# A change to a kernel

A Trainium2 kernel in raw Bass. Each change is traced through the code before it is run; then its result is given, and at the end why.

## The inputs

From the reference program:

~~~python
D_MODEL = 2048
BATCH = 1
SEQ = 256
DEPTH = 1
N_META = 16
BLOCK = 128
PAD = BLOCK - N_META
MIX_W = D_MODEL
GROUP_W = MIX_W // 4
SSM_W = GROUP_W
SSM_H = 16
SSM_G = SSM_W // SSM_H
SSM_P = 64
ML_HEADS = 4
ML_DH = GROUP_W // ML_HEADS
ML_CONV = 4
FX_HEADS = 4
FX_DH = GROUP_W // FX_HEADS
POOL_WINDOWS = (2, 4, 8, 16)
POOL_GW = GROUP_W // len(POOL_WINDOWS)
D_FF = 4 * D_MODEL
EPS = 1e-6
NEG = -1e30
IN_SPLIT = (SSM_W, GROUP_W, GROUP_W, GROUP_W, GROUP_W, ML_HEADS, ML_HEADS, GROUP_W, GROUP_W, GROUP_W, FX_HEADS, GROUP_W)
IN_COLS = sum(IN_SPLIT)
F32 = jnp.float32
_first_inputs = first_inputs
_narrow_inputs = first_inputs
DEPTH_2 = 2
MLA_HEADS = 8
MLA_NOPE_DIM = 128
MLA_ROPE_DIM = 64
MLA_V_DIM = 128
Q_LORA_RANK = 512
KV_LORA_RANK = 256
MLA_WIDTH = MLA_HEADS * MLA_V_DIM
RET_HEADS = 8
RET_QK_DIM = 128
RET_V_DIM = 128
RET_WIDTH = RET_HEADS * RET_V_DIM
RET_CHUNK = 128
MIX_WIDTH = MLA_WIDTH + RET_WIDTH
D_FF_2 = 4 * D_MODEL
Q_BLOCK = 128
def setup_inputs(seed=0):
    out = dict(first_inputs(seed))
    for name, value in second_inputs(seed + 1).items():
        if name != "x":
            out[name + "_2"] = value
    return out
def setup_inputs(seed=0):
    import zlib
    import numpy as np
    out = dict(_drawn_inputs(seed))
    spreads = {}
    factors = {'attn_norm_2': 8.0,
     'q_norm_2': 8.0,
     'kv_norm_2': 8.0,
     'w_uq_2': 4.157,
     'beta_attn_2': 64.0,
     'beta_ret_2': 8.0,
     'mlp_norm_2': 8.0,
     'final_norm_2': 7.726}
    for name, (base, spread) in spreads.items():
        noise = np.random.default_rng([zlib.crc32(name.encode()), seed]).standard_normal(out[name].shape)
        drawn = base * np.exp(spread * noise) if base else spread * noise
        out[name] = __import__('jax').numpy.asarray(drawn.astype(out[name].dtype))
    for name, factor in factors.items():
        out[name] = (out[name] * factor).astype(out[name].dtype)
    return out
~~~

## The kernel

This version passes the check below. Parts that the changes do not touch are left out, as marked.

~~~python
import math
from contextlib import ExitStack
import numpy as np
import concourse.bass as bass
from concourse import mybir
F32 = mybir.dt.float32
F32R = mybir.dt.float32r
I32 = mybir.dt.int32
ALU = mybir.AluOpType
ACT = mybir.ActivationFunctionType
AX = mybir.AxisListType
P = 128
D = 2048
KD = D // P
CHUNKS = D // 512
SEQ = 256
RT = SEQ // P
META = 16
L = META + SEQ
FF = 4 * D
EPS = 1e-6
# ... lines 22 to 30 left out
SSM_G, SSM_H, SSM_P = 32, 16, 64
ST = SSM_G * SSM_P // P
UT = SSM_G * SSM_H // P
# ... lines 34 to 36 left out
DEPTH2 = 2
# ... lines 38 to 43 left out
ROPE_BASE = 10000.0
LOG_GAMMA = [math.log1p(-2.0 ** (-5 - h)) for h in range(HEADS2)]
V_PRE_MIX, V_PRE_FFN, V_LAM_RE, V_LAM_IM, V_LOG_DT, V_D, V_GLU_B, V_CONV, V_ML_G, V_POOL = (
    0, 16, 32, 48, 64, 80, 84, 92, 124, 128)
# ... lines 48 to 55 stand in the diff
    tri = np.where(s <= t, 0.0, NEG)
    zero = np.zeros((P, P))
    select = np.zeros((P, HEADS1, P))
    for h in range(HEADS1):
# ... lines 60 to 63 left out
    parts = dict(
        ident=np.eye(P),
        eps=np.full((P, 1), EPS),
# ... lines 67 to 73 left out
    at, place = 0, {}
# ... lines 75 to 79 left out
STAGES = dict(
    first_norm=dict(ss=1, rsr=1, xn=2, tr=KD, trhi=KD, xt=KD), w_in1=dict(quad=10, tile=18, evA=36),
# ... lines 82 to 88 left out
U_STAGE, GATE_STAGE = 0, 1
# ... lines 90 to 100 left out
def column_groups():
    out, panel, done, ev = {}, 0, 0, 0
# ... lines 103 to 133 left out
    def stage(self, name):
        at = {}
        for k, steps in STAGES[name].items():
            n = self.n[k]
            at[k] = n
            self.n[k] = n + steps
        if "done" in at:
            at["chunks"], at["end"] = STAGES[name]["done"] + 1, 4 * self.n["quad"]
        return at
    def peek(self, name):
        n = dict(self.n)
        at = self.stage(name)
# ... lines 146 to 152 left out
def build(nc, A, out, place, n_const):
    with ExitStack() as ctx:
        def sb(name, shape, dtype=F32):
            return ctx.enter_context(nc.sbuf_tensor(name, shape, dtype))
        raw = sb("raw", [P, 4, 2048])
        whi = sb("whi", [P, 2, 2048], F32R)
        wlo = sb("wlo", [P, 2, 2048], F32R)
        xT_at = -(-nc.sbuf_base // 32) * 32
        xT1 = sb("xT", [P, KD, 2, L], F32R)
# ... lines 162 to 164 left out
        stage = sb("stage", [P, 4, 2 * SEQ], F32R)
        under_xT = nc.alloc_sbuf_tensor_at("under_xT", [P, 4096], F32, offset=xT_at + 4 * KD // 2 * 2 * SEQ)
        under_stage = nc.alloc_sbuf_tensor_at("under_stage", [P, 4 * 2 * SEQ], F32, offset=stage_at)
        x = sb("x", [P, RT, D])
        big = sb("big", [P, 16384])
# ... lines 170 to 172 left out
        cst = sb("cst", [P, n_const])
        cols = sb("cols", [P, V_ALL])
        def layer_cols(layer):
            return cols[:, V_LAYER + layer * V_PER_LAYER:V_LAYER + (layer + 1) * V_PER_LAYER]
        ss = sb("ss", [P, 24])
        ss_parts = ss[:, 16:24]
        rs = sb("rs", [P, 16])
        R_ATTN, R_Q, R_KV, R_MLA, R_FFN, R_POST = 0, 2, 4, 6, 8, 10
        ps = ctx.enter_context(nc.psum_tensor("ps", [P, 8, 512], F32))
# ... lines 182 to 184 left out
        ident = const("ident")
        eps = const("eps")
        select = const("select").rearrange("p (h n) -> p h n", h=HEADS1)
        def carve(mem, at, *shape):
            n = int(np.prod(shape))
            v = mem[:, at:at + n]
            if len(shape) == 2:
                return v.rearrange("p (a b) -> p a b", a=shape[0])
            if len(shape) == 3:
                return v.rearrange("p (a b c) -> p a b c", a=shape[0], b=shape[1])
            return v
        hT = carve(big, 0, FF // P, SEQ)
        pT = carve(big, 0, 36, L)
        WORK = 36 * L
        bur, bui, st1, st2, st3, st4 = [carve(big, WORK + 2 * L * i, 2, L) for i in range(2, 8)]
        prm = carve(big, WORK + 16 * L, 15, ST)
# ... lines 201 to 203 left out
        zb = carve(big, WORK + 1024, 2, ST, 32)
# ... lines 205 to 222 left out
        gcol = carve(flat_x, 11 * L + 1028, 24)
        em = carve(flat_x, 11 * L + 1052, RT, HEADS1)
        hst = carve(flat_x, 11 * L + 1060, 8)
# ... lines 226 to 239 stand in the diff
        proj = carve(big, 0, RT, W_IN2)
        qn = carve(big, RT * W_IN2, RT, HEADS2, DN + DR)
        HW = RT * W_IN2 + RT * 1536
        qkT = carve(big, HW, 512)
        soft = carve(big, HW + 512, 2, 384)
        prob = carve(big, HW + 1280, 384)
# ... lines 246 to 259 left out
        meanvar = carve(small, 2016, 2 * HEADS2, 2)
        up_lo = sb("up_lo", [P, 2, SEQ])
        flat_up = up_lo[:, :, :].rearrange("p a n -> p (a n)")
# ... lines 263 to 276 stand in the diff
            return ps[0:rows, bank, at:at + n]
        def chunk_done(at, i):
            return (sig["pan"], at["end"]) if i == at["chunks"] - 1 else (sig["done"], at["done"] + i + 1)
        @block.sync
        def _(sp):
            st = Steps()
            def quad(Q, src, view, first=False):
                for u in range(4):
                    if not first:
                        sp.wait_ge(sig["lo"], 4 * Q + u - 3)
                    sp.dma_start(view(raw[:, u, :]), src(u)).then_inc(sig[f"raw{u}"], 16)
# ... lines 288 to 290 left out
                return lambda slot: slot[:, 0:k * width].rearrange("p (k n) -> p k n", k=k)
            def square(w, rows0, c0):
                return w[rows0:rows0 + 512, c0].rearrange("(k p) n -> p k n", p=P)
# ... lines 294 to 306 stand in the diff
                quad(Q + q, lambda u: w[u % 2 * 1024:u % 2 * 1024 + 1024, c0 + u // 2 * 256:c0 + u // 2 * 256 + 256].rearrange(
                    "(k p) n -> p k n", p=P), tiled(8, 256), first)
            st.stage("first_norm")
            Q = st.stage("w_in1")["quad"]
            group(U_STAGE, first=True)
            with nc.allow_non_contiguous_dma(reason="vectors and small blocks"):
                for c, part in enumerate(("re", "im")):
                    b = A[f"ssm_b_{part}"].rearrange("o g p h -> (o g p) h").rearrange("(j q) h -> q j h", q=P)
                    sp.dma_start(load_b[:, c, :, :], b).then_inc(sig["ld_ssm"], 16)
                    cc = A[f"ssm_c_{part}"].rearrange("o g h p -> (o g h) p").rearrange("(a q) p -> q a p", q=P)
                    for d in range(2):
                        sp.dma_start(load_c[:, c, :, 64 * d:64 * d + 64], cc).then_inc(sig["ld_ssm"], 16)
                first = P + 1
                sp.dma_start(cst[:, first:n_const], A["constants"][:, first:n_const]).then_inc(sig["ld_cst2"], 16)
                sp.dma_start(pool_w, A["pool_w"].rearrange("o g c d -> c (o g) d")).then_inc(sig["ld_pw"], 16)
# ... lines 322 to 406 left out
        def _(pe):
            st = Steps()
            mm, tr = pe.matmul, pe.transpose
# ... lines 410 to 436 left out
            def keep_busy(n, bank=0):
                for _ in range(n):
                    mm(psum(bank, P), ident, ident, start=True, stop=True)
# ... lines 440 to 454 left out
            def up(norm_at, even=0, between=None, chunk=None):
# ... lines 456 to 458 left out
                def group(Q, g4, bank, wait_tiles, first=False, between=None):
                    for u in range(4):
                        pe.wait_ge(sig["hi"], 4 * Q + u + 1)
                        for j in range(4):
# ... lines 463 to 466 left out
                            for kk in range(4):
                                k = 4 * u + kk
                                c = kk * 512 + j * P
                                if first and chunk and j == 0 and kk % 2 == 0:
                                    pe.wait_ge(sig["xt"], norm_at["xt"] + k // 2 + 1)
# ... lines 472 to 486 left out
                group(Q, at["upd"], even, False, first=True, between=between)
                group(Q + 1, at["upd"] + 4, odd, False)
                with pe.Fori(1, 8) as i:
# ... lines 490 to 523 stand in the diff
                            if first and pair == j == 0:
                                pe.wait_ge(sig["xt"], norm_at["xt"] + k + 1)
                            hi = whi[:, u % 2, c:c + P]
                            mm(psum(j, L), hi, xT1[:, k, 0, :], start=k == 0, stop=False)
                            mm(psum(j, L), hi, xT1[:, k, 1, :], start=False, stop=False)
                    def low(j):
                        if j == 0:
                            need_panel(Q + q, u)
                        for kk in range(8):
                            k, c = 8 * half + kk, kk * 256 + j * P
                            last = mm(psum(j, L), wlo[:, u % 2, c:c + P], xT1[:, k, 0, :], start=False, stop=k == KD - 1)
                        if half and j == 0:
# ... lines 536 to 541 stand in the diff
                                pe.wait_ge(sig["evG"], len(GATES))
                            before = tiles_before(q) + 2 * pair + j - 1
                            if before > 0:
                                pe.wait_ge(sig["evA"], before)
# ... lines 546 to 557 stand in the diff
                    if u + 1 in after:
                        after[u + 1]()
            def gates():
                for u in range(4):
                    pe.wait_ge(sig["hi"], 4 * (Q + GATE_STAGE) + u + 1)
                    if u == 0:
                        pe.wait_ge(sig["evA"], 3)
                    for kk in range(4):
                        k, hi = 4 * u + kk, whi[:, u % 2, kk * P:(kk + 1) * P]
# ... lines 567 to 573 left out
            def c_blocks():
                pe.wait_ge(sig["xt"], norm_at["xt"] + KD)
# ... lines 576 to 580 left out
            def b_blocks():
# ... lines 582 to 619 left out
                    pe.wait_ge(sig["evA"], tiles_before(4))
# ... lines 621 to 638 left out
                    pe.wait_ge(sig["evA"], tiles_before(4) + 2)
                else:
                    pe.wait_ge(sig["evA"], tiles_before(5))
# ... lines 642 to 658 left out
                    pe.wait_ge(sig["evA"], tiles_before(LAST))
# ... lines 660 to 718 left out
            def glu_panel(n, j):
# ... lines 720 to 725 left out
                for part in range(2):
                    for kk in range(4):
                        c = kk * 256 + part * P
                        hi, lo = whi[:, s, c:c + P], wlo[:, s, c:c + P]
# ... lines 730 to 1104 left out
        def _(act):
            st = Steps()
            fn = act.activation
            def split(Q, u, width, used=True):
                act.wait_ge(sig[f"raw{u}"], 16 * (Q + 1))
                if used:
                    act.wait_ge(sig["pan"], 4 * Q + u - 1)
                act.copy(whi[:, u % 2, 0:width], raw[:, u, 0:width]).then_inc(sig["hi"], 1)
            def quad(Q, width, then={}, begun=0):
                for u in range(4):
                    if u >= begun:
                        split(Q, u, width)
                    if u + 1 in then:
                        then[u + 1]()
# ... lines 1119 to 1127 left out
            def norm(name, gains, at_big, col, bank_of=lambda b: 4 + b % 4):
                at = st.stage(name)
                def square(r):
                    fn(big[:, at_big + r * D:at_big + (r + 1) * D], x[:, r, :], ACT.Square,
                       accum_out=ss[:, col + r:col + r + 1])
# ... lines 1133 to 1140 left out
            def up(then, extra={}, even=0):
                odd = 4 - even
                at = st.stage("up")
                Q, t0, u0 = at["quad"], at["tile"], at["upd"]
                def tiles(g, bank, first=False):
                    for j in range(4):
                        if j < 3:
                            act.wait_ge(sig["tile"], t0 + 3 * g + j + 1)
                        else:
                            act.wait_ge(sig["pan"], 4 * Q + 4 * g + 4)
                        if j >= 2 or not first:
                            act.wait_ge(sig["upd"], u0 + 4 * g + j - 1)
                        act.copy(up_lo[:, j % 2, :], psum(bank + j, SEQ, at=SEQ)).then_inc(sig["uph"], 1)
# ... lines 1154 to 1159 left out
            def square_chunks(r, chunks, scale, done=None, to=junk):
                for i, n in enumerate(chunks):
                    if done is not None:
                        act.wait_ge(*chunk_done(done, len(chunks) * r + i))
                    fn(to[:, r, n * 512:(n + 1) * 512], psum(mix_bank(r, n)), ACT.Square, scale=scale,
                       accum_out=ss_parts[:, 4 * r + n:4 * r + n + 1]).then_inc(sig["sq"], 1)
            def post(at, scale):
                for r in range(RT):
                    square_chunks(r, (2, 3), scale(r), at)
                    act.wait_ge(sig["ssum"], at["ssum"] + r + 1)
                    fn(rs[:, R_POST + r:R_POST + r + 1], ss[:, R_POST + r:R_POST + r + 1], ACT.Sqrt, scale=1.0 / D,
# ... lines 1171 to 1205 stand in the diff
            w_in = at
            def tiles(q, pair):
                n = tiles_before(q) // 2 + pair
                for j in range(2):
                    if j == 0:
                        act.wait_ge(sig["tile"], w_in["tile"] + n + 1)
                    else:
                        act.wait_ge(sig["pan"], 4 * (w_in["quad"] + q) + 2 * pair + 2)
                    act.copy(pT[:, PROJECTED[q][1] + 2 * pair + j, :], psum(j, L)).then_inc(sig["evA"], 1)
            def gate_tiles():
                act.wait_ge(sig["pan"], 4 * (Q + GATE_STAGE) + 4)
                act.wait_ge(sig["zeros"], 1)
                for j, (c0, q, width) in enumerate(GATES):
                    act.copy(graw[0:HEADS1, j, :], ps[q:q + HEADS1, 0, 0:L]).then_inc(sig["evG"], 1)
            def gate_logs():
                act.wait_ge(sig["s5rot"], 1)
                act.wait_ge(sig["ld_gb"], 48)
                act.wait_ge(sig["evG"], len(GATES))
# ... lines 1224 to 1236 left out
            def values_out(t, h, bank, width, into, intoM):
# ... lines 1238 to 1240 left out
                act.copy(intoM, psum(bank, P, META, at=SEQ)).then_inc(sig["vev"], 1)
# ... lines 1242 to 1245 left out
            def fox_exp(h):
                act.wait_ge(sig["fp"], h + 1)
                for r, (c0, c1) in enumerate(((0, META + P), (META + P, 416))):
                    last = fn(fox_p[:, c0:c1], fox_p[:, c0:c1], ACT.Exp, scale=DH ** -0.5, bias=hl[:, h, r:r + 1],
                              accum_out=hl[:, h, 2 + r:3 + r])
                last.then_inc(sig["fe"], 1)
            def fox_turned(h):
                act.wait_ge(sig["fx"], h + 1)
                act.copy(fox_pT, psum(7, 384))
                act.copy(fox_pM[0:META, :], psum(6, SEQ, META)).then_inc(sig["ft"], 1)
# ... lines 1256 to 1278 stand in the diff
                split(Q + GATE_STAGE, u, 4 * P)
                if u == 0:
                    tiles(U_STAGE, 1)
# ... lines 1282 to 1336 left out
            def high(k0, t0, done):
                act.copy(xT[:, k0:k0 + 4, 0:SEQ], pT[:, t0:t0 + 4, tok]).then_inc(sig[done], 1)
# ... lines 1339 to 1430 left out
            for layer in range(DEPTH2):
# ... lines 1432 to 1440 left out
                def square(r, at_big, col):
                    fn(big[:, at_big + r * D:at_big + (r + 1) * D], x[:, r, :], ACT.Square,
                       accum_out=ss[:, col + r:col + r + 1])
# ... lines 1444 to 1446 left out
                def high(p):
                    act.wait_ge(sig[f"raw{p % 4}"], 16 * (at["quad"] + p // 4 + 1))
                    act.wait_ge(sig["pan"], P0 + p - 1)
                    act.copy(whi[:, p % 2, 0:panel_width(p)], raw[:, p % 4, 0:panel_width(p)]).then_inc(sig["hi"], 1)
# ... lines 1451 to 1456 left out
                def latent_squares():
# ... lines 1458 to 1460 left out
                    for r in range(RT):
                        fn(spare[:, 512 * r:512 * r + 512], proj[:, r, C_Q:C_KV], ACT.Square,
                           accum_out=ss[:, R_Q + r:R_Q + r + 1])
                        fn(spare[:, 1024 + 256 * r:1280 + 256 * r], proj[:, r, C_KV:C_KR], ACT.Square,
                           accum_out=ss[:, R_KV + r:R_KV + r + 1])
# ... lines 1466 to 1617 left out
            def squares(r, part, c0, c1):
                return fn(big[:, 4096 + r * D + c0:4096 + r * D + c1], x[:, r, c0:c1], ACT.Square,
                          accum_out=ss_parts[:, 4 * r + part:4 * r + part + 1])
# ... lines 1621 to 1636 left out
        def _(dve):
            st = Steps()
            tt, ts, stt, copy = dve.tensor_tensor, dve.tensor_scalar, dve.scalar_tensor_tensor, dve.tensor_copy
            MUL, ADD, SUB = ALU.mult, ALU.add, ALU.subtract
            def split(Q, u, width):
                dve.wait_ge(sig["hi"], 4 * Q + u + 1)
                tt(wlo[:, u % 2, 0:width], raw[:, u, 0:width], whi[:, u % 2, 0:width].bitcast(F32), SUB).then_inc(sig["lo"], 1)
            def quad(Q, width, then={}, begun=0):
                for u in range(4):
                    if u >= begun:
                        split(Q, u, width)
                    if u + 1 in then:
                        then[u + 1]()
# ... lines 1650 to 1674 left out
            def up(then, extra={}, even=0):
# ... lines 1676 to 1678 left out
                def tiles(g, bank):
                    for j in range(4):
                        dve.wait_ge(sig["uph"], h0 + 4 * g + j + 1)
                        tt(up_lo[:, j % 2, :], psum(bank + j, SEQ), up_lo[:, j % 2, :], ADD)
                        dve.drain()
                        stt(hT[:, bass.ds(4 * g + j, 1), :].rearrange("p o n -> p (o n)"), up_lo[:, j % 2, :], 0.0,
                            up_lo[:, j % 2, :], ALU.max, MUL).then_inc(sig["upd"], 1)
# ... lines 1686 to 1691 left out
            def post(scale=None, first=mo):
                at = st.stage("post")
                def total(r):
                    dve.wait_ge(sig["sq"], at["sq"] + 6 + 2 * r)
                    dve.tensor_reduce(ss[:, R_POST + r:R_POST + r + 1], ss_parts[:, 4 * r:4 * r + 4], AX.X, ADD)\
                        .then_inc(sig["ssum"], 1)
                def chunk(n):
                    return slice(n * 512, (n + 1) * 512)
                def scales(r):
                    s = rs[:, R_POST + r:R_POST + r + 1]
                    dve.wait_ge(sig["ss"], at["ss"] + r + 1)
# ... lines 1703 to 1708 left out
                def gained(r, n):
                    dve.wait_ge(sig["sq"], at["sq"] + 4 * (n // 2) + 2 * r + n % 2 + 1)
                    tt((first if n < 2 else mo)[:, r, chunk(n)], psum(mix_bank(r, n)), gain[:, chunk(n)], MUL)
                def added(r, n):
                    s = rs[:, R_POST + r:R_POST + r + 1]
                    last = stt(x[:, r, chunk(n)], (first if n < 2 else mo)[:, r, chunk(n)], s, x[:, r, chunk(n)], MUL, ADD)
# ... lines 1715 to 1751 stand in the diff
                for c in range(2):
                    blocks = psum(4 + c).rearrange("p (j g h) -> p j g h", j=ST, g=2)
                    for g in range(2):
                        q = slice(64 * g, 64 * g + 64)
                        last = ts(Ct[q, c, :, 16 * g:16 * g + 16], blocks[q, :, g, :], -1.0 if c else 1.0, None, MUL)
# ... lines 1757 to 1769 stand in the diff
                ts(pr(8), pr(8), -1.0, None, ADD)
                tt(pr(10), pr(10), pr(11), ADD)
                dve.drain()
                dve.reciprocal(pr(10), pr(10))
                tt(pr(11), pr(8), lam_re, MUL)
# ... lines 1775 to 1784 left out
            def b_blocks():
                dve.wait_ge(sig["ld_ssm"], 16 * N_SSM_LOADS)
                dve.wait_ge(sig["zeros"], 1)
# ... lines 1788 to 1820 left out
            def turn(s):
# ... lines 1822 to 1837 left out
                dve.wait_ge(sig["evA"], tiles_before(5) + tiles[-1] + 1)
# ... lines 1839 to 1884 left out
            def fox_tops(h):
                dve.wait_ge(sig["fsc"], h + 1)
                if h:
                    dve.wait_ge(sig["fx"], h)
                tt(fox_p, psum(6, 416), const("mask_fox"), ADD).then_inc(sig["fl"], 1)
# ... lines 1890 to 1893 left out
                ts(hl[:, h, 0:RT], hl[:, h, 6:6 + RT], -(DH ** -0.5), None, MUL).then_inc(sig["fp"], 1)
            def fox_weights(h):
                dve.wait_ge(sig["fe"], h + 1)
                dve.reciprocal(hl[:, h, 4:4 + RT], hl[:, h, 2:2 + RT])
                dve.drain()
                for r, (c0, c1) in enumerate(fox_spans):
                    last = ts(fox_p[:, c0:c1], fox_p[:, c0:c1], hl[:, h, 4 + r:5 + r], None, MUL)
                last.then_inc(sig["fn"], 1)
# ... lines 1902 to 1910 stand in the diff
                s = q - 2
                split(Q + q, 0, D)
                if q - 5 in range(HEADS1):
# ... lines 1914 to 1982 left out
            def low(k0, source, high, done):
                dve.wait_ge(sig[high], 1)
                tt(xT[:, k0:k0 + 4, SEQ:2 * SEQ], source, xT[:, k0:k0 + 4, 0:SEQ].bitcast(F32), SUB).then_inc(sig[done], 1)
# ... lines 1986 to 2153 left out
                def low(p):
                    dve.wait_ge(sig["hi"], P0 + p + 1)
                    w = panel_width(p)
                    tt(wlo[:, p % 2, 0:w], raw[:, p % 4, 0:w], whi[:, p % 2, 0:w].bitcast(F32), SUB).then_inc(sig["lo"], 1)
# ... lines 2158 to 2361 left out
            for r in range(RT):
                add(1, (r,))
                dve.wait_ge(sig["sq"], st.n["sq"] + r + 1)
                dve.tensor_reduce(ss[:, r:r + 1], ss_parts[:, 4 * r:4 * r + 3], AX.X, ADD).then_inc(sig["ssum"], 1)
                dve.wait_ge(sig["ss"], st.n["ss"] + r + 1)
                dve.reciprocal(rs[:, r:r + 1], rs[:, r:r + 1]).then_inc(sig["rsr"], 1)
                dve.drain()
                for n in (2, 3):
                    c = slice(n * 512, (n + 1) * 512)
                    stt(mo[:, r, c], x[:, r, c], rs[:, r:r + 1], gain[:, c], MUL, MUL).then_inc(sig["fin1"], 1)
        @block.gpsimd
        def _(pool):
            st = Steps()
# ... lines 2375 to 2415 stand in the diff
                    t = rt1.rearrange("p j (k b) -> p j k b", b=FINE)
                    pair = slice(2 * s, 2 * s + 2)
                    fc, fs = [v[:, pair, :].unsqueeze(2).to_broadcast([P, 2, COARSE, FINE]) for v in (fine_c, fine_s)]
                    cc, cs = [v[:, pair, :].unsqueeze(3).to_broadcast([P, 2, COARSE, FINE]) for v in (coarse_c, coarse_s)]
                    if s >= 2:
                        pool.wait_ge(sig["yst"], s - 1)
# ... lines 2422 to 2429 left out
                    tt(rot_s, rot_s, t, ADD).then_inc(sig["s5rot"], 1)
                    pool.drain()
                def window_means(g):
                    u, n = pT[:, T_PU + g, :], 1
                    source = u
                    for step in range(g + 1):
                        to = rt1[:, step % 2, :]
# ... lines 2437 to 2450 left out
                pool.wait_ge(sig["evA"], tiles_before(9))
# ... lines 2452 to 2528 left out
def wrap(dve, angle, out, turns):
    dve.tensor_scalar(turns, angle, 1.0 / TWO_PI, ROUND, ALU.mult, ALU.add)
    dve.drain()
    dve.tensor_scalar(turns, turns, -ROUND, None, ALU.add)
    for part in (PI_A, PI_B, PI_C):
        dve.drain()
        dve.scalar_tensor_tensor(out, turns, -part, angle if part == PI_A else out, ALU.mult, ALU.add)
    dve.drain()
    dve.tensor_scalar(out, out, 3.1415925, -3.1415925, ALU.min, ALU.max)
# ... lines 2538 to 2555 left out
~~~

## The check

Each version is built for the chip and then run in the instruction-level simulator with its race detector on. The run must end, and the outputs must be finite and agree with the reference within bounds. A version can fail by a data race, a semaphore race, a deadlock, NaN or inf, wrong values, a read of memory that it has not written, or a refusal by the build. The simulator fills memory that was never written with NaN and refuses most reads of bytes that still belong to an earlier tile.

## Change 1, to the kernel above

~~~diff
--- before.py
+++ after.py
@@ -48,8 +48,9 @@
 V_LAYER, V_PER_LAYER = 132, 54
 V_ATTN, V_QN, V_KVN, V_BETA, V_MLP = 0, 16, 20, 22, 38
 V_ALL = V_LAYER + DEPTH2 * V_PER_LAYER
-N_ROW_LOADS, N_ROW_LOADS2 = 8, 1 + 6 * DEPTH2
+N_ROW_LOADS, N_ROW_LOADS2 = 7, 1 + 6 * DEPTH2
 N_SSM_LOADS = 6
+M_SQUARED, M_SUMMED, M_ROOT, M_INVERSE, M_SCALED, M_TURNED, M_GAINED, M_HIGH, M_LOW = range(1, 10)
 NEG = -1e30
 def constants():
     t, s = np.arange(P)[:, None], np.arange(P)[None, :]
@@ -226,14 +227,20 @@
         gbias = carve(flat_x, 11 * L + 1068, 3)
         ones = carve(flat_x, 11 * L + 1071, 1)
         FINE, COARSE = 16, L // 16
-        fine_c, fine_s = [carve(under_stage, ST * FINE * i, ST, FINE) for i in range(2)]
-        coarse_c, coarse_s = [carve(under_stage, 2 * ST * FINE + ST * COARSE * i, ST, COARSE) for i in range(2)]
-        dbl = [carve(under_stage, 2 * ST * (FINE + COARSE) + ST * FINE // 2 * i, ST, FINE // 2) for i in range(4)]
-        soft_f = carve(under_stage, 2 * ST * (FINE + COARSE), 2, L)
+        TABLE = 2 * COARSE
+        table_c, table_s = [carve(under_stage, ST * TABLE * i, ST, TABLE) for i in range(2)]
+        fine_c, fine_s = [t[:, :, 0:FINE] for t in (table_c, table_s)]
+        coarse_c, coarse_s = [t[:, :, FINE:FINE + COARSE] for t in (table_c, table_s)]
+        dbl = [carve(big, 6816 + ST * FINE * i, ST, 2, FINE // 2) for i in range(4)]
+        soft_f = carve(under_stage, 2 * ST * TABLE, 2, L)
         mo = carve(big, 0, RT, D)
         junk = carve(big, 4096, RT, D)
         mo1, junk1 = carve(under_xT, 0, RT, 1024), carve(under_xT, 2048, RT, 1024)
-        xm = big[0:META, 6144:8192]
+        META_COLS = D // 8
+        xm = carve(big, 6144, META_COLS)
+        meta_t = carve(big, 6400, META_COLS)
+        meta_mask, meta_sums = carve(big, 4352, P), carve(big, 4480, META)
+        ang = carve(big, 6656, 5, 2 * ST)
         colrow = [carve(big, 8192, P), carve(big, WORK + 16 * L + 15 * ST, P)]
         dt_rows = big[V_LOG_DT:V_LOG_DT + ST, 8448:8450]
         gain = small[:, :]
@@ -263,14 +270,14 @@
         pool_w = carve(flat_up, 0, 4, P)
         pos_i = sb("pos_i", [P, RT], I32)
         names = ["raw0", "raw1", "raw2", "raw3", "rawg0", "rawg1", "rawg2", "rawg3",
-                 "ar", "bct", "bt", "bu", "bur", "cols", "cpy", "ct", "cv1", "cv2", "dS", "em", "evA",
-                 "evD", "evT", "fe", "fin", "fl", "fmix", "fn", "fp", "fsc", "ft", "fv", "fx", "g1", "g2",
+                 "ar", "bt", "bu", "cols", "cpy", "ct", "cv1", "cv2", "dS", "em", "evA",
+                 "evD", "evT", "fe", "fin", "fl", "fmix", "fn", "fp", "fsc", "ft", "fv", "fx", "g2",
                  "g3", "g4", "g5", "gel", "gn", "gsh", "gst", "hi", "hn", "ld_cst", "ld_dt", "dtr", "ld_gain", "ld_gb",
                  "ld_pos", "ld_pw", "ld_rows", "ld_ssm", "ld_x", "ld_xm", "ld_xr", "lo", "mix", "mlx", "msc", "g3f", "fxs", "fxl", "pxs", "pxl", "sxs", "sxl", "mxs", "mxl",
                  "msq", "mst", "mtr", "mx", "nb", "nh", "nv", "oo", "pan", "pl", "pm", "pr", "prm_a", "prm_b",
                  "pt", "pw", "resid", "rope", "rot", "rota", "sc", "sg", "sm", "ss", "st_out", "sth", "stl",
                  "tT", "tr", "trhi", "upd", "uph", "vev", "vtr", "vv", "wm", "wr", "xn", "xp",
-                 "xt", "gsq", "grc", "ret", "msum", "mla", "done", "rsr", "tile", "sq", "ssum", "yps", "yst", "yt", "prm_c", "s5rot", "yev", "ld_x1", "ld_cst2", "evG", "ld_rows2", "zeros", "cpy2", "rawh0", "rawh1", "rawh2", "rawh3", "xmn", "xmh", "xmq", "xnp", "xnh", "zb", "zs", "xf", "fin0", "fin1", "evR", "oq", "mls", "slu"]
+                 "xt", "gsq", "grc", "ret", "msum", "mla", "done", "rsr", "tile", "sq", "ssum", "yps", "yst", "yt", "prm_c", "s5rot", "yev", "ld_x1", "ld_cst2", "evG", "ld_rows2", "zeros", "cpy2", "rawh0", "rawh1", "rawh2", "rawh3", "xnp", "xnh", "zb", "zs", "xf", "fin0", "fin1", "evR", "oq", "mls", "slu", "meta", "ld_g", "gcl", "xsq", "xna", "hi0"]
         sig = {n: ctx.enter_context(nc.semaphore(n)) for n in names}
         block = ctx.enter_context(nc.Block())
         def psum(bank, n=512, rows=P, at=0):
@@ -294,13 +301,23 @@
             def tokens(r, loaded):
                 sp.dma_start(x[:, r, :], A["x"][0, r * P:(r + 1) * P, :]).then_inc(sig[loaded], 16)
             tokens(0, "ld_x")
-            sp.dma_start(xm, A["meta_tokens"]).then_inc(sig["ld_xm"], 16)
             tokens(1, "ld_x1")
+            def early(row, src):
+                sp.dma_start(colrow[0][row:row + src.shape[0], :], src).then_inc(sig["ld_rows"], 16)
             def vector(row, src):
                 t, at = divmod(row, P)
                 sp.dma_start(colrow[t][at:at + src.shape[0], :], src).then_inc(sig["ld_rows2"], 16)
             rows_of = lambda v: v.rearrange("o (k n) -> (o k) n", n=P)
             w = A["w_in"][0]
+            with nc.allow_non_contiguous_dma(reason="vectors"):
+                sp.dma_start(dt_rows, A["ssm_log_dt"].rearrange("o (j g) -> (o j) g", g=2)).then_inc(sig["ld_dt"], 16)
+                early(V_PRE_FFN, rows_of(A["g_pre_ffn"]))
+                early(V_LAM_RE, A["ssm_lam_re"].rearrange("o (j g) p -> (o j) (g p)", g=2))
+                early(V_LAM_IM, A["ssm_lam_im"].rearrange("o (j g) p -> (o j) (g p)", g=2))
+                early(V_D, A["ssm_d"].rearrange("o (k g) h -> (o k) (g h)", k=UT))
+                early(V_GLU_B, rows_of(A["ssm_glu_b"]))
+                early(V_CONV, A["ml_conv_w"].rearrange("o t (k n) -> (o t k) n", n=P))
+                early(V_ML_G, rows_of(A["ml_norm_g"]))
             Q = None
             def group(q, first=False):
                 c0 = PROJECTED[q][0]
@@ -490,34 +507,42 @@
                     group(Q + 2 * i, at["upd"] + 8 * i, even, True)
                     group(Q + 2 * i + 1, at["upd"] + 8 * i + 4, odd, True)
                 return at
-            pe.wait_ge(sig["ld_cst"], 16)
-            keep_busy(12, 1)
-            pe.wait_ge(sig["ld_rows"], 16 * N_ROW_LOADS)
-            pe.wait_ge(sig["dtr"], 1)
-            tr(psum(0, P), colrow[0], ident).then_inc(sig["cpy"], 1)
-            keep_busy(12, 1)
             norm_at = st.stage("first_norm")
             def rows_in(k0, k1):
                 for k in range(k0, k1):
                     if k >= 4:
                         pe.wait_ge(sig["xt"], norm_at["xt"] + k - 3)
                     c = slice(k * P, (k + 1) * P)
-                    tr(psum(4 + k % 4, META), xm[:, c], ident[0:META, 0:META])
                     for r in range(RT):
-                        last = tr(psum(4 + k % 4, P, at=META + P * r), x[:, r, c], ident)
+                        last = tr(psum(4 + k % 4, P, at=P * r), x[:, r, c], ident)
                     last.then_inc(sig["tr"], 1)
-            pe.wait_ge(sig["xmn"], 1)
+            pe.wait_ge(sig["ld_cst"], 16)
+            keep_busy(5, 1)
+            pe.wait_ge(sig["meta"], M_SQUARED)
+            mm(psum(3, 1), meta_mask, ss[:, 2:3], start=True, stop=True).then_inc(sig["meta"], 1)
+            pe.wait_ge(sig["ld_g"], 16)
+            tr(psum(6, KD), colrow[0][0:KD, :], ident[0:KD, 0:KD]).then_inc(sig["gcl"], 1)
+            keep_busy(4, 1)
+            pe.wait_ge(sig["meta"], M_SCALED)
+            for j in range(2):
+                last = tr(psum(2, P, at=P * j), xm[:, P * j:P * j + P], ident)
+            last.then_inc(sig["meta"], 1)
+            keep_busy(5, 1)
+            pe.wait_ge(sig["xna"], 1)
             pe.wait_ge(sig["xn"], norm_at["xn"] + 1)
             rows_in(0, 4)
             pe.wait_ge(sig["xn"], norm_at["xn"] + 2)
             rows_in(4, 8)
-            pe.wait_ge(sig["cols"], 1)
+            pe.wait_ge(sig["ld_rows"], 16 * N_ROW_LOADS)
+            pe.wait_ge(sig["dtr"], 1)
+            tr(psum(3, P, at=SEQ), colrow[0], ident).then_inc(sig["cpy"], 1)
             at = st.stage("w_in1")
             Q = at["quad"]
             def project(q, after={}, first=False):
                 for u in range(4):
                     pair, half = divmod(u, 2)
-                    pe.wait_ge(sig["hi"], 4 * (Q + q) + u + 1)
+                    if not (first and u == 0):
+                        pe.wait_ge(sig["hi"], 4 * (Q + q) + u + 1)
                     def high(j):
                         for kk in range(8):
                             k, c = 8 * half + kk, kk * 256 + j * P
@@ -536,6 +561,33 @@
                             last.then_inc(sig["tile"], 1)
                         elif j:
                             last.then_inc(sig["pan"], 1)
+                    def both_high():
+                        pe.wait_ge(sig["meta"], M_LOW)
+                        for k in range(8):
+                            if k < 6:
+                                pe.wait_ge(sig["hi0"], k // 2 + 1)
+                            else:
+                                pe.wait_ge(sig["hi"], 4 * (Q + q) + 1)
+                            pe.wait_ge(sig["xt"], norm_at["xt"] + k + 1)
+                            for j in range(2):
+                                hi = whi[:, 0, k * 256 + j * P:k * 256 + j * P + P]
+                                mm(psum(j, L), hi, xT1[:, k, 0, :], start=k == 0, stop=False)
+                                mm(psum(j, L), hi, xT1[:, k, 1, :], start=False, stop=False)
+                    if first and u == 0:
+                        both_high()
+                        pe.wait_ge(sig["xnp"], 1)
+                        pe.wait_ge(sig["xnh"], 1)
+                        rows_in(8, 12)
+                        low(0)
+                        rows_in(12, KD)
+                        low(1)
+                        continue
+                    if first and u == 1:
+                        high(0)
+                        high(1)
+                        low(0)
+                        low(1)
+                        continue
                     for j in range(2):
                         if half == 0:
                             if q == 2 and pair == j == 0:
@@ -546,12 +598,6 @@
                         high(j)
                         if half:
                             low(j)
-                        if first and u == 0:
-                            if j == 0:
-                                pe.wait_ge(sig["xmh"], 1)
-                                pe.wait_ge(sig["xnp"], 1)
-                                pe.wait_ge(sig["xnh"], 1)
-                            rows_in(8 + 4 * j, 12 + 4 * j)
                     if half == 0:
                         low(0)
                         low(1)
@@ -1171,35 +1217,30 @@
                        bias=eps).then_inc(sig["ss"], 1)
             first = st.stage("first_norm")
             with nc.allow_non_contiguous_dma(reason="vectors"):
-                def vector(row, src):
-                    act.dma_start(colrow[0][row:row + src.shape[0], :], src).then_inc(sig["ld_rows"], 16)
-                rows_of = lambda v: v.rearrange("o (k n) -> (o k) n", n=P)
-                act.dma_start(dt_rows, A["ssm_log_dt"].rearrange("o (j g) -> (o j) g", g=2)).then_inc(sig["ld_dt"], 16)
-                vector(V_PRE_MIX, rows_of(A["g_pre_mix"]))
-                vector(V_PRE_FFN, rows_of(A["g_pre_ffn"]))
-                vector(V_LAM_RE, A["ssm_lam_re"].rearrange("o (j g) p -> (o j) (g p)", g=2))
-                vector(V_LAM_IM, A["ssm_lam_im"].rearrange("o (j g) p -> (o j) (g p)", g=2))
-                vector(V_D, A["ssm_d"].rearrange("o (k g) h -> (o k) (g h)", k=UT))
-                vector(V_GLU_B, rows_of(A["ssm_glu_b"]))
-                vector(V_CONV, A["ml_conv_w"].rearrange("o t (k n) -> (o t k) n", n=P))
-                vector(V_ML_G, rows_of(A["ml_norm_g"]))
+                act.dma_start(cst[:, 0:P + 1], A["constants"][:, 0:P + 1]).then_inc(sig["ld_cst"], 16)
+                act.dma_start(xm, A["meta_tokens"].rearrange("m (b n) -> (m b) n", n=META_COLS)).then_inc(sig["ld_xm"], 16)
+                act.dma_start(colrow[0][V_PRE_MIX:V_PRE_MIX + KD, :], A["g_pre_mix"].rearrange("o (k n) -> (o k) n", n=P))\
+                    .then_inc(sig["ld_g"], 16)
             act.wait_ge(sig["ld_cst"], 16)
             root_table()
-            act.wait_ge(sig["ld_x"], 16)
-            fn(big[:, 0:D], x[:, 0, :], ACT.Square, accum_out=ss[:, 0:1])
-            act.wait_ge(sig["xmq"], 1)
-            fn(rs[0:META, 2:3], ss[0:META, 2:3], ACT.Sqrt, scale=1.0 / D, bias=eps[0:META, :])
+            act.wait_ge(sig["meta"], M_SUMMED)
+            fn(rs[:, 2:3], psum(3, 1), ACT.Sqrt, scale=1.0 / D, bias=eps).then_inc(sig["meta"], 1)
             act.wait_ge(sig["ld_x1"], 16)
-            fn(big[:, D:2 * D], x[:, 1, :], ACT.Square, accum_out=ss[:, 1:2])
+            fn(big[:, 3072:4096], x[:, 1, 0:1024], ACT.Square, accum_out=ss[:, 3:4])
+            act.wait_ge(sig["xsq"], 1)
+            fn(rs[:, 0:1], ss[:, 0:1], ACT.Sqrt, scale=1.0 / D, bias=eps)
             act.drain()
-            fn(rs[:, 0:RT], ss[:, 0:RT], ACT.Sqrt, scale=1.0 / D, bias=eps).then_inc(sig["ss"], 1)
+            act.wait_ge(sig["xsq"], 2)
+            fn(rs[:, 1:2], ss[:, 3:4], ACT.Sqrt, scale=1.0 / D, bias=ss[:, 1:2]).then_inc(sig["ss"], 1)
+            act.wait_ge(sig["meta"], M_GAINED)
+            fn(xT1[:, :, 0, 0:META], meta_t.rearrange("p (k m) -> p k m", m=META), ACT.Copy).then_inc(sig["meta"], 1)
             act.wait_ge(sig["rsr"], first["rsr"] + 1)
-            fn(xm[:, 0:D // 2], xm[:, 0:D // 2], ACT.Copy, scale=rs[0:META, 2:3]).then_inc(sig["xmn"], 1)
+            fn(x[:, 1, 0:512], x[:, 1, 0:512], ACT.Copy, scale=rs[:, 1:2]).then_inc(sig["xna"], 1)
             def rows_hi(k0, k1):
-                act.wait_ge(sig["cols"], 1)
+                act.wait_ge(sig["gcl"], 2)
                 for k in range(k0, k1):
                     act.wait_ge(sig["tr"], first["tr"] + k + 1)
-                    fn(xT1[:, k, 0, :], psum(4 + k % 4, L), ACT.Copy, scale=cols[:, V_PRE_MIX + k:V_PRE_MIX + k + 1])\
+                    fn(xT1[:, k, 0, META:L], psum(4 + k % 4, SEQ), ACT.Copy, scale=cols[:, V_PRE_MIX + k:V_PRE_MIX + k + 1])\
                         .then_inc(sig["trhi"], 1)
             at = st.stage("w_in1")
             Q = at["quad"]
@@ -1256,23 +1297,23 @@
             def fox_out(h):
                 act.wait_ge(sig["fv"], h + 1)
                 act.copy(pT[:, T_FQ + h, tok], psum(7, SEQ)).then_inc(sig["fmix"], 1)
-            for u in range(4):
-                if u == 0:
-                    act.wait_ge(sig["cols"], 1)
-                    fn(prm[:, 0, :], cols[:, V_LOG_DT:V_LOG_DT + ST], ACT.Exp).then_inc(sig["prm_a"], 1)
-                    rows_hi(0, 4)
-                split(Q, u, D, used=u >= 2)
-                if u == 0:
-                    rows_hi(4, 8)
-                    act.wait_ge(sig["prm_b"], 1)
-                    fn(prm[:, 7, :], prm[:, 1, :], ACT.Exp)
-                    fn(prm[:, 5, :], prm[:, 4, :], ACT.Sin)
-                    fn(prm[:, 6, :], prm[:, 3, :], ACT.Sin).then_inc(sig["prm_a"], 1)
-                    rows_hi(8, 12)
-                if u == 1:
-                    rows_hi(12, KD)
-                if u == 2:
-                    tiles(U_STAGE, 0)
+            act.wait_ge(sig["raw0"], 16 * (Q + 1))
+            for i in range(4):
+                rows_hi(2 * i, 2 * i + 2)
+                c = slice(512 * i, 512 * i + 512)
+                act.copy(whi[:, 0, c], raw[:, 0, c]).then_inc(sig["hi0" if i < 3 else "hi"], 1)
+            rows_hi(8, 12)
+            split(Q, 1, D, used=False)
+            rows_hi(12, KD)
+            act.wait_ge(sig["cols"], 1)
+            fn(prm[:, 0, :], cols[:, V_LOG_DT:V_LOG_DT + ST], ACT.Exp).then_inc(sig["prm_a"], 1)
+            split(Q, 2, D)
+            act.wait_ge(sig["prm_b"], 1)
+            fn(prm[:, 7, :], prm[:, 1, :], ACT.Exp)
+            fn(ang[:, 3, :], ang[:, 1, :], ACT.Sin)
+            fn(ang[:, 4, :], ang[:, 2, :], ACT.Sin).then_inc(sig["prm_a"], 1)
+            tiles(U_STAGE, 0)
+            split(Q, 3, D)
             for u in range(4):
                 act.wait_ge(sig[f"rawg{u}"], 16)
                 act.wait_ge(sig[f"rawh{u}"], 16)
@@ -1715,37 +1756,58 @@
                     if r:
                         last.then_inc(sig["resid"], 1)
                 return gained, total, scales, added
+            first = st.stage("first_norm")
+            dve.wait_ge(sig["ld_cst"], 16)
+            dve.tensor_reduce(meta_sums, ident.rearrange("p (m b) -> p m b", m=META), AX.X, ADD)
+            dve.drain()
+            copy(meta_mask.rearrange("p (m b) -> p m b", m=META), meta_sums.unsqueeze(2).to_broadcast([P, META, 8]))
             dve.wait_ge(sig["ld_xm"], 16)
-            stt(big[0:META, 2 * D:3 * D], xm, 1.0, xm, MUL, MUL, accum_out=ss[0:META, 2:3]).then_inc(sig["xmq"], 1)
+            stt(big[:, 4096:4352], xm, 1.0, xm, MUL, MUL, accum_out=ss[:, 2:3]).then_inc(sig["meta"], 1)
+            dve.wait_ge(sig["ld_x"], 16)
+            stt(big[:, 0:D], x[:, 0, :], 1.0, x[:, 0, :], MUL, MUL, accum_out=ss[:, 0:1]).then_inc(sig["xsq"], 1)
+            dve.wait_ge(sig["meta"], M_ROOT)
+            dve.reciprocal(rs[:, 2:3], rs[:, 2:3]).then_inc(sig["meta"], 1)
+            dve.wait_ge(sig["ld_x1"], 16)
+            stt(big[:, D:D + 1024], x[:, 1, 1024:D], 1.0, x[:, 1, 1024:D], MUL, MUL, accum_out=ss[:, 1:2])
+            dve.drain()
+            ts(ss[:, 1:2], ss[:, 1:2], 1.0 / D, EPS, MUL, ADD).then_inc(sig["xsq"], 1)
+            dve.wait_ge(sig["gcl"], 1)
+            copy(cols[:, 0:KD], psum(6, KD)).then_inc(sig["gcl"], 1)
+            dve.wait_ge(sig["meta"], M_TURNED)
+            dve.drain()
+            tt(meta_t.rearrange("p (b j m) -> p b j m", b=8, j=2), psum(2, META_COLS).rearrange("p (j m b) -> p b j m", j=2, m=META),
+               cols[:, 0:KD].rearrange("p (b j) -> p b j", j=2).unsqueeze(3).to_broadcast([P, 8, 2, META]), MUL)\
+                .then_inc(sig["meta"], 1)
+            dve.wait_ge(sig["ss"], first["ss"] + 1)
+            dve.reciprocal(rs[:, 0:RT], rs[:, 0:RT]).then_inc(sig["rsr"], 1)
+            dve.drain()
+            ts(x[:, 0, 0:512], x[:, 0, 0:512], rs[:, 0:1], None, MUL).then_inc(sig["xn"], 1)
+            for r in range(RT):
+                last = ts(x[:, r, 512:1024], x[:, r, 512:1024], rs[:, r:r + 1], None, MUL)
+            last.then_inc(sig["xn"], 1)
+            dve.wait_ge(sig["meta"], M_HIGH)
+            tt(xT1[:, :, 1, 0:META], meta_t.rearrange("p (k m) -> p k m", m=META), xT1[:, :, 0, 0:META].bitcast(F32), SUB)\
+                .then_inc(sig["meta"], 1)
             dve.wait_ge(sig["ld_dt"], 16)
             copy(colrow[0][V_LOG_DT:V_LOG_DT + ST, :].rearrange("j (g p) -> j g p", g=2),
                  dt_rows.unsqueeze(2).to_broadcast([ST, 2, SSM_P])).then_inc(sig["dtr"], 1)
-            first = st.stage("first_norm")
-            dve.wait_ge(sig["ss"], first["ss"] + 1)
-            dve.reciprocal(rs[:, 0:RT], rs[:, 0:RT])
-            dve.reciprocal(rs[0:META, 2:3], rs[0:META, 2:3]).then_inc(sig["rsr"], 1)
-            dve.drain()
-            for c in (slice(0, D // 4), slice(D // 4, D // 2)):
-                for r in range(RT):
-                    last = ts(x[:, r, c], x[:, r, c], rs[:, r:r + 1], None, MUL)
-                last.then_inc(sig["xn"], 1)
-            dve.wait_ge(sig["cpy"], 1)
-            copy(cols[:, 0:P], psum(0, P)).then_inc(sig["cols"], 1)
             def rows_lo(k0, k1):
                 for k in range(k0, k1):
                     dve.wait_ge(sig["trhi"], first["trhi"] + k + 1)
-                    stt(xT1[:, k, 1, :], psum(4 + k % 4, L), cols[:, V_PRE_MIX + k:V_PRE_MIX + k + 1],
-                        xT1[:, k, 0, :].bitcast(F32), MUL, SUB).then_inc(sig["xt"], 1)
+                    stt(xT1[:, k, 1, META:L], psum(4 + k % 4, SEQ), cols[:, V_PRE_MIX + k:V_PRE_MIX + k + 1],
+                        xT1[:, k, 0, META:L].bitcast(F32), MUL, SUB).then_inc(sig["xt"], 1)
             lam_re, lam_im = cols[:, V_LAM_RE:V_LAM_RE + ST], cols[:, V_LAM_IM:V_LAM_IM + ST]
             pr = lambda i: prm[:, i, :]
             def angles():
                 dve.wait_ge(sig["prm_a"], 1)
                 tt(pr(1), lam_re, pr(0), MUL)
-                tt(pr(2), lam_im, pr(0), MUL)
-                dve.drain()
-                wrap(dve, pr(2), pr(4), pr(3))
-                dve.drain()
-                ts(pr(3), pr(4), 0.5, None, MUL).then_inc(sig["prm_b"], 1)
+                tt(ang[:, 0, 0:ST], lam_im, pr(0), MUL)
+                dve.drain()
+                ts(ang[:, 0, ST:2 * ST], ang[:, 0, 0:ST], float(FINE), None, MUL)
+                dve.drain()
+                wrap(dve, ang[:, 0, :], ang[:, 1, :], ang[:, 2, :])
+                dve.drain()
+                ts(ang[:, 2, :], ang[:, 1, :], 0.5, None, MUL).then_inc(sig["prm_b"], 1)
             def c_blocks():
                 dve.wait_ge(sig["zeros"], 1)
                 dve.wait_ge(sig["ct"], 1)
@@ -1757,13 +1819,13 @@
                 last.then_inc(sig["yev"], 1)
             def first_power():
                 dve.wait_ge(sig["prm_a"], 2)
-                tt(pr(6), pr(6), pr(6), MUL)
-                dve.drain()
-                ts(pr(6), pr(6), -2.0, 1.0, MUL, ADD).then_inc(sig["prm_c"], 1)
+                tt(ang[:, 4, :], ang[:, 4, :], ang[:, 4, :], MUL)
+                dve.drain()
+                ts(ang[:, 4, :], ang[:, 4, :], -2.0, 1.0, MUL, ADD).then_inc(sig["prm_c"], 1)
             def powers():
                 dve.drain()
-                tt(pr(8), pr(7), pr(6), MUL)
-                tt(pr(9), pr(7), pr(5), MUL)
+                tt(pr(8), pr(7), ang[:, 4, 0:ST], MUL)
+                tt(pr(9), pr(7), ang[:, 3, 0:ST], MUL)
                 tt(pr(10), lam_re, lam_re, MUL)
                 tt(pr(11), lam_im, lam_im, MUL)
                 dve.drain()
@@ -1902,9 +1964,10 @@
             Q = st.stage("w_in1")["quad"]
             rows_lo(0, 4)
             ts(x[:, 1, D // 2:D], x[:, 1, D // 2:D], rs[:, 1:2], None, MUL).then_inc(sig["xnh"], 1)
-            angles()
             rows_lo(4, 8)
-            quad(Q, D, {1: lambda: (first_power(), rows_lo(8, KD)), 3: powers, 4: b_blocks})
+            dve.wait_ge(sig["cpy"], 1)
+            copy(cols[:, KD:P], psum(3, P - KD, at=SEQ + KD)).then_inc(sig["cols"], 1)
+            quad(Q, D, {1: lambda: rows_lo(8, KD), 2: lambda: (angles(), first_power()), 3: powers, 4: b_blocks})
             quad(Q + GATE_STAGE, 4 * P, {1: b_rows, 3: c_blocks})
             dve.wait_ge(sig["ld_cst2"], 16)
             for q in range(2, LAST + 1):
@@ -2375,41 +2438,35 @@
             tt, ts = pool.tensor_tensor, pool.tensor_scalar
             MUL, ADD, SUB = ALU.mult, ALU.add, ALU.subtract
             with nc.allow_non_contiguous_dma(reason="vectors and small blocks"):
-                first = P + 1
-                pool.dma_start(cst[:, 0:first], A["constants"][:, 0:first]).then_inc(sig["ld_cst"], 16)
                 for r in range(RT):
                     pool.dma_start(pos_i[:, r:r + 1], A["positions_2"][0, r * P:(r + 1) * P].unsqueeze(1)).then_inc(sig["ld_pos"], 16)
                 pool.memset(zb, 0.0)
                 pool.memset(graw[:, 2, :], 0.0)
                 pool.memset(rope_cs[:, 0:L], 0.0)
                 pool.memset(Ct, 0.0).then_inc(sig["zeros"], 1)
+                pool.wait_ge(sig["meta"], M_INVERSE)
+                ts(xm, xm, rs[:, 2:3], None, MUL).then_inc(sig["meta"], 1)
                 pool.wait_ge(sig["rsr"], 1)
-                ts(xm[:, D // 2:D], xm[:, D // 2:D], rs[0:META, 2:3], None, MUL).then_inc(sig["xmh"], 1)
                 ts(x[:, 0, D // 2:D], x[:, 0, D // 2:D], rs[:, 0:1], None, MUL).then_inc(sig["xnp"], 1)
-                def doubled(table_c, table_s, at):
-                    n = 1
-                    while n < FINE:
-                        cn, sn = [t[:, :, at + n - 1:at + n].to_broadcast([P, ST, n]) for t in (table_c, table_s)]
-                        d = [v[:, :, 0:n] for v in dbl]
-                        pool.drain()
-                        tt(d[0], table_c[:, :, at:at + n], cn, MUL)
-                        tt(d[1], table_s[:, :, at:at + n], sn, MUL)
-                        tt(d[2], table_s[:, :, at:at + n], cn, MUL)
-                        tt(d[3], table_c[:, :, at:at + n], sn, MUL)
-                        pool.drain()
-                        tt(table_c[:, :, at + n:at + 2 * n], d[0], d[1], SUB)
-                        tt(table_s[:, :, at + n:at + 2 * n], d[2], d[3], ADD)
-                        n *= 2
                 def powers():
                     pool.memset(coarse_c[:, :, 0:1], 1.0)
                     pool.memset(coarse_s[:, :, 0:1], 0.0)
-                    pool.tensor_copy(fine_c[:, :, 0], prm[:, 6, :])
-                    pool.tensor_copy(fine_s[:, :, 0], prm[:, 5, :])
-                    doubled(fine_c, fine_s, 0)
-                    pool.drain()
-                    pool.tensor_copy(coarse_c[:, :, 1:2], fine_c[:, :, FINE - 1:FINE])
-                    pool.tensor_copy(coarse_s[:, :, 1:2], fine_s[:, :, FINE - 1:FINE])
-                    doubled(coarse_c, coarse_s, 1)
+                    c, s = [t.rearrange("p j (t k) -> p j t k", t=2) for t in (table_c, table_s)]
+                    for to, turn in ((c, 4), (s, 3)):
+                        pool.tensor_copy(to[:, :, :, 0], ang[:, turn, :].rearrange("p (t j) -> p j t", t=2))
+                    n = 1
+                    while n < FINE:
+                        cn, sn = [t[:, :, :, n - 1:n].to_broadcast([P, ST, 2, n]) for t in (c, s)]
+                        d = [v[:, :, :, 0:n] for v in dbl]
+                        pool.drain()
+                        tt(d[0], c[:, :, :, 0:n], cn, MUL)
+                        tt(d[1], s[:, :, :, 0:n], sn, MUL)
+                        tt(d[2], s[:, :, :, 0:n], cn, MUL)
+                        tt(d[3], c[:, :, :, 0:n], sn, MUL)
+                        pool.drain()
+                        tt(c[:, :, :, n:2 * n], d[0], d[1], SUB)
+                        tt(s[:, :, :, n:2 * n], d[2], d[3], ADD)
+                        n *= 2
                     pool.drain()
                 def rotations(s):
                     rot_c, rot_s = [v.rearrange("p j (k b) -> p j k b", b=FINE) for v in rot[s % 2]]
~~~

### Trace

1. The hunks, in order.
- Constants: `N_ROW_LOADS` 8→7; `M_SQUARED..M_LOW` = 1..9 for the new semaphore `meta`.
- Carves: `table_c/table_s` in `under_stage`; `dbl`, `xm`, `meta_t`, `meta_mask`, `meta_sums`, `ang` in `big`.
- Semaphores: six names out (`bct`, `bur`, `g1`, `xmn`, `xmh`, `xmq`), six in (`meta`, `ld_g`, `gcl`, `xsq`, `xna`, `hi0`).
- SP: takes seven row loads and `ld_dt`; the old meta load goes.
- PE: meta sum in bank 3, gain transpose in bank 6, meta transpose in bank 2, column transpose in bank 3; `both_high` for the first panel.
- ACT: loads `ld_cst`, `ld_xm`, `ld_g`; new roots; first panel copied in four pieces.
- DVE: meta chain, squares, gains, `angles`, split `cols` copy.
- Pool: scales `xm`; fine and coarse tables doubled together.

2. Load counts. `early` is called for FFN, LAM_RE, LAM_IM, D, GLU_B, CONV and ML_G: seven, so 112 = 16*7. Rows 0–15 come under `ld_g`, rows 64–79 from DVE under `dtr`. PE waits `ld_g`, `ld_rows` and `dtr` before `tr(psum(3, P, at=SEQ), colrow[0], ident)`, so all 128 rows are written.

3. Space in `big`. DVE and ACT squares use 0:2048, 2048:3072 and 3072:4096; the meta square 4096:4352; mask 4352:4480; sums 4480:4496; `xm` 6144:6400; `meta_t` 6400:6656; `ang` 160 words to 6816; `dbl` 4*256 words to 7840; `colrow[0]` from 8192. Nothing overlaps. In `under_stage`, tables take 2*16*34 = 1088 words and `soft_f` 544 more, 1632 of 2048.

4. The `meta` chain. Can two increments meet one wait? DVE→1; PE waits 1→2; ACT waits 2→3; DVE waits 3→4; Pool waits 4→5; PE waits 5→6; DVE waits 6→7; ACT waits 7→8; DVE waits 8→9; PE waits 9. Each increment follows a wait on the previous value, so the chain is serial.

5. Meta arithmetic. `ident` reduced over groups of eight gives 1 where p//8 == m; broadcast, the mask joins the eight partitions of one token. Partition (m b) holds columns 256b..256b+255. The product puts each token's sum on its eight partitions. The transpose for j lands at (j m b); the view `"p (j m b) -> p b j m"` stores k = 2b+j, matching `meta_t` as (k m) and gain column 2b+j. The `tt` has one PSUM input, as the Trainium skill's PSUM page requires.

6. Row statistics. Row 0 is squared whole by DVE (`xsq` 1). Row 1 is split: ACT 0:1024 into `ss[:,3]`, DVE 1024:2048 into `ss[:,1]`, then `ts(..., 1.0 / D, EPS, MUL, ADD)` after a drain. ACT waits `xsq` 2 and has drained since its accumulation, so sqrt(ss3/D + ss1) is right. DVE's reciprocal waits `ss`.

7. Scaling coverage. Row 0: DVE 0:512 and 512:1024, Pool the rest (`xnp`). Row 1: ACT 0:512 (`xna`), DVE 512:1024 and the rest (`xnh`). `rows_in(0, 4)` waits `xna` and `xn`+1; `rows_in(4, 8)` `xn`+2; later rows both `xnp` and `xnh`. Each part is scaled once, before its transpose.

8. PSUM reuse. Bank 6 receives gains, then the transpose for k=2. Is the DVE copy finished? PE waits `xn`, incremented by DVE after that copy. Bank 3: ACT's read of column 0 precedes `meta` 3, and PE has since waited 5. Bank 2 is read by DVE before `meta` 7, and PE waits 9 before projecting. In banks 4–7, `rows_in` waits `xt` of k-4, set after both the ACT and DVE reads. These are closed by the whole bank, not merely by address.

9. First panel, Q=0. ACT pieces i cover whi columns 512i, which is k=2i and 2i+1. k=0 waits `hi0` 1, k=5 waits 3, k=6 and 7 wait `hi` 1. Four copies give three `hi0` and one `hi`, so later `hi` counts are kept. `low(1)` at u=0 still raises `pan` to 1; at u=1 `low(0)` raises `tile` and `low(1)` raises `pan` to 2.

10. Deadlock trial. DVE: `rows_lo(0,8)`, wait `cpy`, split 0, `rows_lo(8,16)`, split 1, angles. PE: rows 0–8, `cpy`, both_high (`xt` 8), rows 8–12 (`xt` 5..8), `low(0)` needing `lo` 1, rows 12–16 needing `xt` 9..12, `low(1)`. ACT: `rows_hi(8, 12)`, split 1 without a `pan` wait, `rows_hi(12, KD)`, wait `cols`, Exp, split 2 on `pan` 1, wait `prm_b`, Sin, tiles on `pan` 2, split 3. `prm_b` comes from DVE after split 1; `pan` 2 needs `lo` 2, which precedes angles. No cycle appears.

11. Overwrites of `wlo`. DVE split 2 follows `hi` 3, which ACT issues after `pan` 1, so PE's reads of wlo slot 0 are over. u=3 follows `pan` 2 likewise.

12. The `continue` for u=0 and 1 skips `after`. Is a callback with key 1 or 2 passed for the first group? That call is left out, so this is unresolved and not charged.

13. Tables. (t k) with 17 per half: half 0 entries 0..15 are fine; half 1 starts at 17, which is coarse[1], and coarse[0] at 16 is memset. `ang` halves are θ and 16θ, matching `"p (t j) -> p j t"`. Trips n=1, 2, 4, 8 fill 16 entries, so coarse reaches index 16. The drains on both sides of each product remain. `ang[:,4]` is 1-2sin² of the half angle, which is the cosine.

14. Lifetime of `ang` and `dbl`. pT tiles 24–28 (272 words each) cover 6656:7840. Could ACT overwrite them while Pool doubles? `gate_logs` waits `s5rot` 1, which Pool raises in `rotations` after its drains. The tile order in `PROJECTED` and the place of `gate_logs` are left out, so only a plausible closing line is visible. Hidden readers of `prm` 5 and 6 cannot be checked either; all printed readers were moved to `ang`.

15. Weighing. Every printed ordering and index closes. The riskiest new access is Pool's use of `dbl` and `ang` under later pT tiles, with `act.wait_ge(sig["s5rot"], 1)` the line that should close it. A race there would be the likeliest failure, but no printed line shows one. The forecast is that the version passes.

Verdict before the run: it passes the check (chance of passing: 75 in 100).

### Result

The version passed the check. It also gave the right result on a Trainium2 chip.

## Why change 1 passed

A near version failed with a data race:

~~~text
PsumBankConflict: PSUM bank conflict (core 0): Activation READ(ps) and the earlier PE WRITE(ps) both use PSUM bank 3, partitions 0-31, and nothing orders them: the earlier instruction is PE instruction #7 and engine Activation is only synchronized with PE instructions through #6.
Prior Instruction I-945 :  PE Matmult wait:S[ld_g]>=16 out=[dt.float32@ps_set+1664:[[4096, 128], [1, 16]]] in=[dt.float32@cst_set:[[2177, 16], [1, 16]], dt.float32@big_set+8192:[[16384, 16], [1, 128]]] start_tensor_calc=True stop_tensor_calc=True is_transpose=True tile_size=(32, 128) tile_position=(0, 0)  update:S[gcl]++1
[cut]
~~~

From that version to this one:

~~~diff
--- before.py
+++ after.py
@@ -522,5 +522,5 @@
             mm(psum(3, 1), meta_mask, ss[:, 2:3], start=True, stop=True).then_inc(sig["meta"], 1)
             pe.wait_ge(sig["ld_g"], 16)
-            tr(psum(3, KD, at=P), colrow[0][0:KD, :], ident[0:KD, 0:KD]).then_inc(sig["gcl"], 1)
+            tr(psum(6, KD), colrow[0][0:KD, :], ident[0:KD, 0:KD]).then_inc(sig["gcl"], 1)
             keep_busy(4, 1)
             pe.wait_ge(sig["meta"], M_SCALED)
@@ -1773,5 +1773,5 @@
             ts(ss[:, 1:2], ss[:, 1:2], 1.0 / D, EPS, MUL, ADD).then_inc(sig["xsq"], 1)
             dve.wait_ge(sig["gcl"], 1)
-            copy(cols[:, 0:KD], psum(3, KD, at=P)).then_inc(sig["gcl"], 1)
+            copy(cols[:, 0:KD], psum(6, KD)).then_inc(sig["gcl"], 1)
             dve.wait_ge(sig["meta"], M_TURNED)
             dve.drain()
~~~

The place most easily broken is bank 3 right after the meta sum. PE writes `psum(3, 1)` and raises `meta` to 2 (`M_SUMMED`); ACT then reads that column in the `Sqrt`. PE's next steps are only `pe.wait_ge(sig["ld_g"], 16)` and the gain transpose, and neither waits for ACT.

In the near version that transpose was `tr(psum(3, KD, at=P), ...)`. The message's offset 1664 is 3*512 + 128, so it is bank 3, other columns. ACT was synchronized only through PE instruction #6, likely the sum matmul; the transpose was #7. The rule, stated by the message and by the Trainium skill's PSUM page, is that two engines must be ordered by bank and 32-partition quadrant, whatever the columns.

This version writes `tr(psum(6, KD), ...)`, and DVE copies from bank 6. The next printed PE write to bank 3 is the column transpose. Before it PE waits `M_SCALED`, which lies beyond ACT's increment to 3. Bank 6 is written again at k = 2 in `rows_in`, after PE's wait on `xn`, which DVE raises behind its gain copy and a later drain.

The trace in hindsight. The forecast was right. Step 8 decided it: it closes bank 3 with PE's wait for `meta` 5 and bank 6 with `xn`, by whole banks. It did not single out the stretch where PE waits only on `ld_g`, and step 15 ranked Pool's `dbl` and `ang` as riskiest instead. Recounts agree: seven loads make 112, tables with `soft_f` fill 1632 of 2048 words, `dbl` ends at 7840, and `meta` runs 1 to 9. Steps 12 and 14 rested on left-out lines: the skipped `after` callbacks, and the tile order, the place of `gate_logs` and hidden readers of `prm`. The pass settles these for the checked run only.

To carry over. When a small PE result is moved into a PSUM bank, check that PE waits for every other engine's outstanding read of that same bank and quadrant, even in different columns; here the wait on the `ld_g` load alone does not order it.
